# A change to a kernel

A Trainium2 kernel in Tile for eight cores. Each change is traced through the code before it is run; then its result is given, and at the end why.

## The inputs

From the reference program:

~~~python
D_MODEL = 1024
BATCH = 1
SEQ = 1024
DEPTH = 1
GRID_W = 64
CTX_LEN = 256
MIX_WIDTH = D_MODEL
FOURIER_HEAD_DIM = 64
FOURIER_WIDTH = MIX_WIDTH // 4
FOURIER_HEADS = FOURIER_WIDTH // FOURIER_HEAD_DIM
SSD_WIDTH = MIX_WIDTH - FOURIER_WIDTH
SSD_HEAD_DIM = 64
SSD_HEADS = SSD_WIDTH // SSD_HEAD_DIM
SSD_GROUPS = 4
SSD_STATE = 128
GROUP_STATE = SSD_GROUPS * SSD_STATE
CONV_WIDTH = 3
CHUNK = 128
D_FF = 2816
N_MOD = 9
MACARON_WEIGHT = 0.5
EPS = 1e-6
CONV_DIM = GROUP_STATE + SSD_WIDTH + GROUP_STATE
PROJ_WIDTH = FOURIER_WIDTH + SSD_WIDTH + CONV_DIM + 2 * SSD_HEADS
kernel_name = 'hybrid_fourier_ssd_dit_layer'
_drawn_inputs = setup_float32
def setup_float32(seed: int = 0) -> dict:
    key = jax.random.key(0)
    ks = iter(jax.random.split(key, 32))
    f32 = jnp.float32
    L = DEPTH
    def normal(shape, scale=1.0):
        return scale * jax.random.normal(next(ks), shape, f32)
    def gain(shape):
        return 1.0 + 0.1 * jax.random.normal(next(ks), shape, f32)
    d = {}
    d['x'] = normal((BATCH, SEQ, D_MODEL))
    d['c'] = normal((BATCH, D_MODEL))
    d['ctx'] = normal((BATCH, CTX_LEN, D_MODEL))
    d['c_ctx'] = normal((D_MODEL,))
    d['ada_w'] = normal((L, D_MODEL, N_MOD * D_MODEL), D_MODEL ** -0.5)
    d['ada_b'] = normal((L, N_MOD * D_MODEL), 0.02)
    d['ffn1_norm_pre'] = gain((L, D_MODEL))
    d['ffn1_norm_post'] = gain((L, D_MODEL))
    d['ffn1_w_gate'] = normal((L, D_MODEL, D_FF), D_MODEL ** -0.5)
    d['ffn1_w_up'] = normal((L, D_MODEL, D_FF), D_MODEL ** -0.5)
    d['ffn1_w_down'] = normal((L, D_FF, D_MODEL), D_FF ** -0.5)
    d['mix_norm_pre'] = gain((L, D_MODEL))
    d['mix_norm_post'] = gain((L, D_MODEL))
    d['w_in'] = normal((L, D_MODEL, PROJ_WIDTH), D_MODEL ** -0.5)
    d['fourier_w'] = normal((L, FOURIER_HEADS, FOURIER_HEAD_DIM, FOURIER_HEAD_DIM), FOURIER_HEAD_DIM ** -0.5)
    d['conv_w'] = normal((L, CONV_WIDTH, CONV_DIM), CONV_WIDTH ** -0.5)
    d['conv_b'] = normal((L, CONV_DIM), 0.02)
    dt_init = jnp.exp(jax.random.uniform(next(ks), (L, 2, SSD_HEADS), f32, math.log(1e-3), math.log(1e-1)))
    d['dt_bias'] = dt_init + jnp.log(-jnp.expm1(-dt_init))
    d['a_log'] = jnp.log(jax.random.uniform(next(ks), (L, 2, SSD_HEADS), f32, 1.0, 16.0))
    d['d_skip'] = gain((L, SSD_HEADS))
    d['ssd_norm'] = gain((L, SSD_WIDTH))
    d['w_out'] = normal((L, MIX_WIDTH, D_MODEL), MIX_WIDTH ** -0.5)
    d['ffn2_norm_pre'] = gain((L, D_MODEL))
    d['ffn2_norm_post'] = gain((L, D_MODEL))
    d['ffn2_w_gate'] = normal((L, D_MODEL, D_FF), D_MODEL ** -0.5)
    d['ffn2_w_up'] = normal((L, D_MODEL, D_FF), D_MODEL ** -0.5)
    d['ffn2_w_down'] = normal((L, D_FF, D_MODEL), D_FF ** -0.5)
    return d
def setup_float32(seed=0):
    import zlib
    import numpy as np
    out = dict(_drawn_inputs(seed))
    spreads = {}
    factors = {'ctx': 4.456, 'c_ctx': 2.676, 'conv_b': 5.161, 'd_skip': 4.935}
    for name, (base, spread) in spreads.items():
        noise = np.random.default_rng([zlib.crc32(name.encode()), seed]).standard_normal(out[name].shape)
        drawn = base * np.exp(spread * noise) if base else spread * noise
        out[name] = jnp.asarray(drawn.astype(out[name].dtype))
    for name, factor in factors.items():
        out[name] = (out[name] * factor).astype(out[name].dtype)
    return out
def setup_inputs():
    return {k: jnp.asarray(v).astype(jnp.bfloat16) for k, v in setup_float32(0).items()}
~~~

## The kernel

This version passes the check below. Parts that the changes do not touch are left out, as marked.

~~~python
import contextlib
import numpy as np
import ml_dtypes
import concourse.bass as bass
from concourse import mybir
BF = mybir.dt.bfloat16
F32 = mybir.dt.float32
ACT = mybir.ActivationFunctionType
ALU = mybir.AluOpType
G8 = [list(range(8))]
ORD = {mybir.EngineType.PE, mybir.EngineType.Activation, mybir.EngineType.DVE, mybir.EngineType.SP}
NX = 130
NCX = 34
NT = NX + NCX
EPS = 1e-6
RING = 20
NEG = -1.0e9
def input_shard_spec():
    r8 = ("core_a", "core_b", "hbm")
    return {"ada_w": (None, r8, None), "c": (None, r8), "c_ctx": (r8,)}
def _consts():
    i = np.arange(128)
    t, l = i[:, None], i[None, :]
    eye = np.eye(128)
    u = (t <= l) * 1.0
    lo = (t >= l) * 1.0
    us = (t < l) * 1.0
    ls = (t > l) * 1.0
    mf = np.where(t > l, NEG, 0.0)
    mb = np.where(t < l, NEG, 0.0)
    ang = 2 * np.pi * np.outer(np.arange(64), np.arange(64)) / 64.0
    c2 = np.kron(np.eye(2), np.cos(ang)) / 256.0
    s2 = np.kron(np.eye(2), -np.sin(ang)) / 256.0
    shared = np.concatenate([eye, u, lo, us, ls, -u, -lo, mf, mb, c2, s2], axis=1)
    percore = np.zeros((8, 128, 2048 + 4 + 36 + 64 + 4), np.float32)
    scan = np.zeros((8, 16, 192), np.float32)
    k8 = np.arange(8)
    for r in range(8):
        j = np.arange(1024)[:, None]
        ll = r * 128 + np.arange(128)[None, :]
        a = 2 * np.pi * ((j * ll) % 1024) / 1024.0
        tab = np.stack([np.cos(a), np.sin(a)], axis=1)
        tab = tab.reshape(8, 128, 2, 128).transpose(1, 0, 2, 3).reshape(128, 2048)
        percore[r, :, :2048] = tab
        percore[r, :, 2048:2052] = [1.0 * (r > 0), 1.0 * (r < 7), 1.0 * (r > 0), 1.0 * (r < 7)]
        sel = np.zeros((128, 36))
        if r > 0:
            sel[32 + 2 * (r - 1) + 1, 0] = 1
            sel[48 + 2 * (r - 1) + 1, 2] = 1
        if r < 7:
            sel[32 + 2 * (r + 1), 1] = 1
            sel[48 + 2 * (r + 1), 35] = 1
        for q in range(32):
            sel[q, 3 + q] = 1
        percore[r, :, 2052:2088] = sel
        fwd = r < 4
        gt = (k8[:, None] > k8[None, :]) * 1.0
        lt = (k8[:, None] < k8[None, :]) * 1.0
        after, before = (gt, lt) if fwd else (lt, gt)
        ax = np.concatenate([np.repeat(after, 8, axis=1), np.ones((8, 64))], axis=1)
        ac = np.concatenate([np.zeros((8, 64)), np.repeat(after, 8, axis=1)], axis=1)
        bx = np.repeat(before, 8, axis=1)
        scan[r, 0::2] = np.concatenate([ax, bx], axis=1)
        scan[r, 1::2] = np.concatenate([ac, np.ones((8, 64))], axis=1)
        m = np.full((2, 8, 8, 8, 8), NEG)
        for mm in range(8):
            m[1, :, mm, :, mm] = 0.0
            for jj in range(8):
                src = range(jj) if fwd else range(jj + 1, 8)
                for ii in src:
                    m[0, ii, mm, jj, mm] = 0.0
        percore[r, :, 2088:2152] = m.reshape(128, 64)
        percore[r, 96:, 2152] = 1
        percore[r, 0, 2153] = 1
        percore[r, 1, 2154] = 1
    return shared.astype(ml_dtypes.bfloat16), percore.astype(ml_dtypes.bfloat16), scan.astype(np.float32)
def kernel(tc, ins, outs):
    nc = tc.nc
    out = outs[0]
    sh_np, pc_np, sc_np = _consts()
    d_sh = nc.inline_tensor(sh_np, name="shconst")
    d_pc = nc.inline_tensor(pc_np, name="pcconst")
    d_sc = nc.inline_tensor(sc_np, name="scconst")
    pid = nc.sync.partition_id()
    vpid = nc.vector.partition_id()
    with (
        contextlib.ExitStack() as es,
        tc.sbuf_pool(name="const", bufs=1) as cp,
        tc.sbuf_pool(name="wg", bufs=1) as wpool,
        tc.sbuf_pool(name="act", bufs=1) as ap_,
        tc.psum_pool(name="ps", bufs=1) as pp,
    ):
        _ms = es.enter_context(tc.manual_schedule(engines=ORD))
        def sb(shape, dt, name, bufs=1, tag=None):
            return ap_.tile(shape, dt, name=name, tag=tag or name, bufs=bufs)
        def ps(shape, name, dt=F32, tag=None, bufs=2):
            return pp.tile(shape, dt, name=name, tag=tag or name, bufs=bufs)
        rows = lambda ap: ap.rearrange("(r p) -> r p", p=128)
        cvec = cp.tile([128, 2], BF, name="cvec")
        nc.sync.dma_start(out=cvec[:, 0:1], in_=ins["c"][0].rearrange("(p o) -> p o", o=1))
        nc.scalar.dma_start(out=cvec[:, 1:2], in_=ins["c_ctx"][:].rearrange("(p o) -> p o", o=1))
        awx = sb([128, 6144], BF, "awx", tag="bigA")
        awb = sb([128, 3072], BF, "awb", tag="bigB")
        nc.sync.dma_start(out=awx[:, 0:2048], in_=ins["ada_w"][0][:, 0:2048])
        sh = cp.tile([128, 11 * 128], BF, name="sh")
        nc.scalar.dma_start(out=sh[:, 0:128], in_=d_sh[:, 0:128])
        IDN, U, L, US, LS, NU, NL, MF, MB, C2, S2 = (sh[:, i * 128:(i + 1) * 128] for i in range(11))
        xr = sb([128, 1024], BF, "xr", tag="cat")
        nc.sync.dma_start(out=xr[:], in_=ins["x"][0, bass.ds(pid * 128, 128), :])
        xc = sb([64, 1024], BF, "xc", tag="orow")
        nc.sync.dma_start(out=xc[0:32, :], in_=ins["ctx"][0, bass.ds(pid * 32, 32), :])
        nc.scalar.dma_start(out=xc[32:48, :], in_=ins["x"][0].rearrange("(c r) d -> c r d", r=128)[:, 0:128:127, :])
        nc.scalar.dma_start(out=xc[48:64, :], in_=ins["ctx"][0].rearrange("(c r) d -> c r d", r=32)[:, 0:32:31, :])
        v1 = cp.tile([80, 128], BF, name="v1")
        nc.scalar.dma_start(out=v1[0:72, :], in_=rows(ins["ada_b"][0]))
        nc.scalar.dma_start(out=v1[72:80, :], in_=rows(ins["ffn1_norm_pre"][0]))
        pc = cp.tile([128, 2156], BF, name="pc")
        nc.sync.dma_start(out=pc[:, 2048:2156], in_=d_pc[bass.ds(pid, 1), :, 2048:2156].rearrange("o p f -> p (o f)"))
        CT = pc[:, 0:2048].rearrange("p (i s l) -> p i s l", i=8, s=2)
        HM = pc[:, 2048:2052]
        SEL = pc[0:64, 2052:2088]
        SMASK = pc[:, 2088:2152]
        CMASK, E0, E1 = pc[:, 2152:2153], pc[0:2, 2153:2154], pc[0:2, 2154:2155]
        v3 = cp.tile([40, 128], BF, name="v3")
        v2 = cp.tile([48, 128], BF, name="v2")
        rowv = cp.tile([128, 1852], BF, name="rowv")
        nc.gpsimd.memset(rowv[:], 0.0)
        scn = cp.tile([16, 192], F32, name="scn")
        fw = cp.tile([128, 2, 128], BF, name="fw")
        nc.gpsimd.memset(fw[:], 0.0)
        def ada_load(t0, nt):
            dst = awb[:] if t0 == 16 else awx[:, 2048:6144]
            nc.sync.dma_start(out=dst, in_=ins["ada_w"][0][:, t0 * 128:(t0 + nt) * 128])
        late = []
        def small(o, i):
            late.append(lambda: nc.sync.dma_start(out=o, in_=i))
        for j, n in enumerate(["ffn1_norm_post", "mix_norm_pre", "mix_norm_post", "ffn2_norm_pre", "ffn2_norm_post"]):
            small(v3[8 * j:8 * j + 8, :], rows(ins[n][0]))
        small(v2[0:42, :], ins["conv_w"][0].rearrange("k (t p) -> (k t) p", p=128))
        small(v2[42:48, :], rows(ins["ssd_norm"][0]))
        small(rowv[0:1, 0:1792], ins["conv_b"][0:1, :])
        small(rowv[0:1, 1792:1816], ins["dt_bias"][0:1].rearrange("o a b -> o (a b)"))
        small(rowv[0:1, 1816:1840], ins["a_log"][0:1].rearrange("o a b -> o (a b)"))
        small(rowv[0:1, 1840:1852], ins["d_skip"][0:1, :])
        small(scn[:], d_sc[bass.ds(pid, 1), :, :].rearrange("o p f -> p (o f)"))
        for pr in range(2):
            for hh in range(2):
                small(fw[64 * hh:64 * hh + 64, pr, 64 * hh:64 * hh + 64], ins["fourier_w"][0, 2 * pr + hh])
        chain = []
        DEP = mybir.DependencyInfo(mybir.DependencyClass.Sync, mybir.DependencyReason.DATA)
        gate = []
        def stream(out_, in_, depth):
            ins_ = nc.sync.dma_start(out=out_, in_=in_)
            ins_ = getattr(ins_, "ins", ins_)
            if gate:
                tc.add_manual_dep(ins_, gate.pop(), DEP)
            if depth and len(chain) >= depth:
                tc.add_manual_dep(ins_, chain[-depth].name, DEP)
            chain.append(ins_)
        def load_cols(w, c0, width, depth=0):
            t = wpool.tile([128, 8, 256], BF, name="wgt", tag="wg", bufs=RING)
            stream(t[:, :, 0:width], w[:, c0:c0 + width].rearrange("(k p) n -> p k n", p=128), depth)
            return t
        def load_down(w, q, depth=0):
            ts = []
            for f0 in (0, 8, 16):
                n = min(8, 22 - f0)
                t = wpool.tile([128, 8, 256], BF, name="wdt", tag="wg", bufs=RING)
                stream(t[:, 0:n, :], w[f0 * 128:(f0 + n) * 128, q * 256:(q + 1) * 256].rearrange("(k p) n -> p k n", p=128), depth)
                ts.append(t)
            return ts
        def load_ffn(pre, depth=0, hook=None):
            g, u = [], []
            for i in range(11):
                g.append(load_cols(ins[pre + "_w_gate"][0], i * 256, 256, depth))
                if hook:
                    hook(2 * i)
                u.append(load_cols(ins[pre + "_w_up"][0], i * 256, 256, depth))
                if hook:
                    hook(2 * i + 1)
            dn = []
            for q in range(4):
                dn.append(load_down(ins[pre + "_w_down"][0], q, depth))
                if hook:
                    hook(22 + q)
            return g, u, dn
        sc = cp.tile([128, 2], BF, name="sc")
        nc.scalar.activation(sc[:], cvec[:], ACT.Silu)
        mhalf = cp.tile([128, 1], F32, name="mhalf")
        nc.vector.memset(mhalf[:], -0.5)
        onesb = cp.tile([128, 512], BF, name="onesb")
        nc.vector.memset(onesb[:], 1.0)
        ones = onesb[:, 0:128]
        onesm = cp.tile([128, 1], BF, name="onesm")
        nc.vector.memset(onesm[:], 1.0 / 1024.0)
        mods = cp.tile([128, 72, 2], F32, name="mods")
        v1t = cp.tile([128, 128], F32, name="v1t")
        v2t = cp.tile([128, 48], F32, name="v2t")
        def ada_part(t0, nt, name, tag):
            pa = ps([128, 32, 2], "pa", tag="s", bufs=1)
            for t in range(nt):
                nc.tensor.matmul(pa[:, t, :], lhsT=(awb if t0 == 16 else awx)[:, (t + 16 * (t0 == 40)) * 128:(t + 1 + 16 * (t0 == 40)) * 128], rhs=sc[:],
                                 start=True, stop=True, skip_group_check=True)
            mine = cp.tile([128, 2 * nt], F32, name="mine" + name)
            mc = nc.vector.tensor_copy(mine[:], pa[:, 0:nt, :].rearrange("p t v -> p (t v)"))
            allp = sb([128, 8, 2 * nt], F32, "allp" + name, tag=tag)
            with tc.collective(replica_groups=G8, shared_outs=[allp[:]], sems=1) as cc:
                inc = cc.remote_dma_broadcast_einops(allp[:], mine[:], remote_sem=cc.sems[0], repeat="R p f -> S p R f")
                trig = cc.last_trigger
                cc.wait_inc(cc.sems[0], inc, acquire=[allp[:]])
            mv = mods[:, t0:t0 + nt, :]
            def finish():
                nc.vector.tensor_reduce(out=mv.rearrange("p t v -> p (t v)"), in_=allp[:].rearrange("p r f -> p f r"), axis=mybir.AxisListType.X, op=ALU.add)
                nc.vector.tensor_tensor(mv, mv, v1t[:, t0:t0 + nt].unsqueeze(2).to_broadcast([128, nt, 2]), op=ALU.add)
            return finish, getattr(mc, "ins", mc)
        def scale_vec(mi, gi, name):
            t = cp.tile([128, 8, 2], F32, name=name)
            nc.vector.scalar_tensor_tensor(t[:], mods[:, mi * 8:mi * 8 + 8, :], 1.0,
                                           v1t[:, gi:gi + 8].unsqueeze(2).to_broadcast([128, 8, 2]),
                                           op0=ALU.add, op1=ALU.mult)
            return t
        def gate_vec(mi, gi, w, name):
            t = cp.tile([128, 8, 2], F32, name=name)
            nc.vector.scalar_tensor_tensor(t[:], mods[:, mi * 8:mi * 8 + 8, :], w,
                                           v1t[:, gi:gi + 8].unsqueeze(2).to_broadcast([128, 8, 2]),
                                           op0=ALU.mult, op1=ALU.mult)
            return t
        pt2 = ps([128, 512], "pt2", tag="g")
        nc.tensor.matmul(pt2[:, 0:80], lhsT=v1[:], rhs=IDN[0:80, 0:80], start=True, stop=True)
        nc.vector.tensor_copy(v1t[:, 0:80], pt2[:, 0:80])
        fin_a, trig_a = ada_part(0, 16, "a", "gy")
        def hook(i):
            if i == 0:
                gate.append(trig_a.name)
            elif i == 5:
                ada_load(16, 24)
            if i >= 2 and late:
                late.pop(0)()
# ... lines 239 to 246 left out
        ms0b = sb([128, 2], BF, "ms0b")
        nc.gpsimd.tensor_tensor(ms0b[:], ms0[:], mhalf[:, 0:1].to_broadcast([128, 2]), op=ALU.pow)
        XT = sb([128, 8, NT], BF, "XT", bufs=2, tag="X2")
        for q in range(3):
# ... lines 251 to 271 left out
        def ssq_mm(p, sq, k, n):
            m = n // 2
            for b in range(2):
                nc.tensor.matmul(p[0:m, b:b + 1], lhsT=sq[:, k, b * m:b * m + m], rhs=onesm[:],
                                 start=(k == 0 and b == 0), stop=(k == 7), skip_group_check=True)
        def affine_k(h, xn, k, A, bi, groups):
            g = None
            for (c0, c1, v) in groups:
                a, s_ = A[:, k, v:v + 1], mods[:, bi * 8 + k, v:v + 1]
                if v == 1 and k not in (3, 7):
                    g = nc.gpsimd.tensor_scalar(h[:, k, c0:c1], xn[:, k, c0:c1], a, s_, op0=ALU.mult, op1=ALU.add)
                    g = getattr(g, "ins", g)
                elif v == 0 and k % 2 == 0:
                    nc.scalar.activation(h[:, k, c0:c1], xn[:, k, c0:c1], ACT.Identity, scale=a, bias=s_)
                else:
                    nc.vector.tensor_scalar(h[:, k, c0:c1], xn[:, k, c0:c1], a, s_, op0=ALU.mult, op1=ALU.add)
            return g
        def warm(n):
            p = ps([128, 512], "warm", tag="u")
            for _ in range(n):
                nc.tensor.matmul(p[:], lhsT=onesb[:, 0:128], rhs=onesb[:], start=True, stop=True, skip_group_check=True)
        def post_pre(ydts, X, sX, Gt, A, bi, groups):
# ... lines 294 to 298 left out
            def sums(k):
                for j, src in enumerate((sq[:, k, :], prods[:, 0, k, :], prods[:, 1, k, :])):
                    for b in range(2):
                        nc.tensor.matmul(p[0:m, 2 * j + b:2 * j + b + 1], lhsT=src[:, b * m:b * m + m], rhs=onesm[:],
                                         start=(k == 0 and j == 0 and b == 0), stop=(k == 7), skip_group_check=True)
# ... lines 304 to 318 left out
            nc.vector.tensor_scalar(ms[:], st6[:, 0:2], EPS, None, op0=ALU.add)
            nc.gpsimd.tensor_tensor(r12[:, 0:2], ms[:], mhalf[0:m, 0:1].to_broadcast([m, 2]), op=ALU.pow)
            t1 = sb([82, 2], F32, "t1")
            nc.vector.tensor_tensor(t1[:], st6[:, 2:4], r12[:, 0:2], op=ALU.mult)
# ... lines 323 to 326 left out
            nc.vector.tensor_copy(rb12[:, 0:2], r12[:, 0:2])
            nc.gpsimd.tensor_tensor(rb12[:, 2:4], t1[:], mhalf[0:m, 0:1].to_broadcast([m, 2]), op=ALU.pow)
            rbs = []
            for i in range(2):
# ... lines 331 to 335 left out
                warm((5, 3)[i])
                rbs.append(rb[:].unsqueeze(1).to_broadcast([128, 2, NT]))
            X2 = sb([128, 8, NT], BF, "X2", bufs=2)
            xn = sb([128, 8, NT], BF, "xn", bufs=1, tag="sq")
# ... lines 340 to 344 left out
            for q in range(4):
                s2 = slice(2 * q, 2 * q + 2)
                nc.vector.tensor_tensor(xn[:, s2, :], X2[:, s2, :], rbs[1], op=ALU.mult)
                for k in (2 * q, 2 * q + 1):
                    affine_k(h, xn, k, A, bi, groups)
            return X2, h
        def ffn_up(h, n, gw, uw, between=None, korder=range(8)):
            a = sb([128, 4096], BF, "ffa", tag="A")[:, 0:22 * NT].rearrange("p (f n) -> p f n", f=22)
            for i in range(11):
                pg = ps([128, 2, 256], "pg", tag="g")
                pu = ps([128, 2, 256], "pu", tag="u")
                if i == 0:
                    for j, k in enumerate(korder):
                        for w, p in ((gw[i], pg), (uw[i], pu)):
                            for f in range(2):
                                nc.tensor.matmul(p[:, f, 0:n], lhsT=w[:, k, f * 128:(f + 1) * 128], rhs=h[:, k, 0:n],
                                                 start=(j == 0 and f == 0), stop=(j == 7), skip_group_check=True)
                else:
                    for w, p in ((gw[i], pg), (uw[i], pu)):
                        for f in range(2):
                            for k in range(8):
                                nc.tensor.matmul(p[:, f, 0:n], lhsT=w[:, k, f * 128:(f + 1) * 128], rhs=h[:, k, 0:n],
                                                 start=(k == 0), stop=(k == 7), skip_group_check=True)
                if between:
                    between(i)
                sg = sb([128, 2, NT], BF, "sg", bufs=2)
                nc.scalar.activation(sg[:, :, 0:n], pg[:, :, 0:n], ACT.Silu)
                nc.vector.tensor_tensor(a[:, 2 * i:2 * i + 2, 0:n], pu[:, :, 0:n], sg[:, :, 0:n], op=ALU.mult)
            return a
        def ffn_down(a, n, dw):
            for dt in range(8):
                py = ps([128, 512], "py", tag="d", bufs=3)
                for f in range(22):
                    nc.tensor.matmul(py[:, 0:n], lhsT=dw[dt // 2][f // 8][:, f % 8, (dt % 2) * 128:(dt % 2) * 128 + 128], rhs=a[:, f, 0:n],
                                     start=(f == 0), stop=(f == 21))
                yield py[:, 0:n]
        GR = [(0, NX, 0), (NX, NT, 1)]
        GX = [(0, 128, 0)]
# ... lines 383 to 386 left out
        diag = cp.tile([128, 42, 128], BF, name="diag")
        a24 = cp.tile([128, 48], F32, name="a24")
        dbig = cp.tile([128, 768], BF, name="dbig")
        fm = cp.tile([128, 2, 256], BF, name="fm")
        gb = cp.tile([128, 1024], BF, name="gb")
        sX = cp.tile([82, 2], F32, name="sX")
        E0f = cp.tile([2, 2], F32, name="E0f")
        nc.vector.tensor_copy(E0f[:, 0:1], E0)
        nc.vector.tensor_copy(E0f[:, 1:2], E1)
        def between(i):
# ... lines 397 to 404 left out
            elif i == 6:
# ... lines 406 to 410 left out
                with tc.issue_after(later["pool"]):
                    for j in range(42):
                        nc.gpsimd.tensor_scalar(diag[:, j, :], IDN, v2t[:, j:j + 1], 1.0, op0=ALU.mult, op1=ALU.mult)
            elif i == 8:
                pb = ps([128, 512], "pb", tag="d", bufs=3)
# ... lines 416 to 426 left out
        for c0, wd in [(2816, 24), (2304, 256), (2560, 256), (1536, 256), (1792, 256), (2048, 256), (0, 256), (1024, 256), (1280, 256),
                       (256, 256), (512, 256), (768, 256)]:
            wcol[c0] = load_cols(win, c0, wd, 3)
            if c0 == 2560:
                nc.sync.dma_start(out=sh[:, 128:1408], in_=d_sh[:, 128:1408])
            if c0 == 768:
                ada_load(40, 32)
        wo = [load_cols(ins["w_out"][0], q * 256, 256, 3) for q in range(4)]
        nc.sync.dma_start(out=pc[:, 0:2048], in_=d_pc[bass.ds(pid, 1), :, 0:2048].rearrange("o p f -> p (o f)"))
        g2, u2 = [], []
        def load_gu(i, depth):
            g2.append(load_cols(ins["ffn2_w_gate"][0], i * 256, 256, depth))
            u2.append(load_cols(ins["ffn2_w_up"][0], i * 256, 256, depth))
        for i in range(2):
            load_gu(i, 2)
# ... lines 442 to 452 left out
        def proj(a0, n, eng):
            p = ps([128, 2, 256], "pj", tag="g")
            for a in range(2):
                col = 1024 + (a0 + a) * 128
                for k in range(8):
                    nc.tensor.matmul(p[:, a, 0:n], lhsT=wcol[col - col % 256][:, k, col % 256:col % 256 + 128], rhs=h[:, k, 0:n],
                                     start=(k == 0), stop=(k == 7), skip_group_check=True)
            if eng is nc.scalar:
                nc.scalar.activation(ut[:, a0:a0 + 2, 0:n], p[:, :, 0:n], ACT.Copy)
            else:
                nc.vector.tensor_copy(ut[:, a0:a0 + 2, 0:n], p[:, :, 0:n])
        def mask(t0, t1, ctx):
            for c0, st, m0 in ((0, 129, 0), (130, 33, 2))[0:2 if ctx else 1]:
                nc.vector.tensor_tensor(ut[:, t0:t1, c0:c0 + st + 1:st], ut[:, t0:t1, c0:c0 + st + 1:st],
                                        HM[:, m0:m0 + 2].unsqueeze(1).to_broadcast([128, t1 - t0, 2]), op=ALU.mult)
        def conv_rows(t0, w, win0, m0, brow, dst):
            p = ps([128, 512], "pcv", tag="u")
            nc.tensor.matmul(p[:, 0:w * 128], lhsT=ones, rhs=rowv[:, brow:brow + w * 128],
                             start=True, stop=False, skip_group_check=True)
            for a in range(w):
                for k in range(3):
                    nc.tensor.matmul(p[:, a * 128:(a + 1) * 128], lhsT=ut[:, t0 + a, win0 + k:win0 + k + 128], rhs=diag[:, k * 14 + t0 + a, :],
                                     start=False, stop=(k == 2), skip_group_check=True)
            nc.scalar.activation(dst[m0:128, :], p[m0:128, 0:w * 128], ACT.Silu)
        def conv_cols(t0, brow, dst):
            p = ps([128, 4, 128], "pcv", tag="u")
            for a in range(4):
                nc.tensor.matmul(p[:, a, :], lhsT=rowv[:, brow + a * 128:brow + (a + 1) * 128], rhs=ones,
                                 start=(a == 0), stop=False, skip_group_check=True)
                for k in range(3):
                    nc.tensor.matmul(p[:, a, :], lhsT=diag[:, k * 14 + t0 + a, :], rhs=ut[:, t0 + a, k:k + 128],
                                     start=False, stop=(k == 2), skip_group_check=True)
            nc.scalar.activation(dst[:], p[:], ACT.Silu)
# ... lines 486 to 496 left out
        proj(12, NT, nc.vector)
        mask(10, 14, True)
        pdc = ps([128, 512], "pdc", tag="s", bufs=1)
        d3 = dta[:].rearrange("p (b c) -> p b c", b=2)
# ... lines 501 to 511 left out
        lam = sb([16, 24], F32, "lam")
        with tc.collective(replica_groups=G8, shared_outs=[lam[:]], sems=1) as cc:
            inc = cc.remote_dma_broadcast_einops(lam[:], lam2[:], remote_sem=cc.sems[0], repeat="R p f -> S (R p) f")
            cc.wait_inc(cc.sems[0], inc, acquire=[lam[:]])
        xs = sb([128, 768], BF, "xs")
        xsc = sb([128, 768], BF, "xsc")
# ... lines 518 to 523 left out
        for t in xdc + [brc]:
            nc.gpsimd.memset(t[0:96, :], 0.0)
        rcv = sb([128, 16, 192], BF, "rcv")
        st = [sb([128, 8, 192], BF, "st%d" % i) for i in range(2)]
        def scaled(dst, src, m0, vec, b, eng):
            hv = lambda t: t[m0:128, b * 384:(b + 1) * 384].rearrange("p (h e) -> p h e", e=64)
            eng.tensor_tensor(hv(dst), hv(src), vec[m0:128, 6 * b:6 * b + 6].unsqueeze(2).to_broadcast([128 - m0, 6, 64]), op=ALU.mult)
# ... lines 531 to 544 left out
        allc = sb([128, 8, 64], F32, "allc", tag="prc")
        cm = tc.collective(replica_groups=G8, shared_outs=[rcv[:], pqa[:], allc[:]], sems=3)
        cc = cm.__enter__()
        rinc = []
        def state_send(kind):
            base = 64 if kind == 0 else 0
            rinc.append(cc.remote_dma_broadcast_einops(rcv[base:base + 64, :, :], st[kind][:], remote_sem=cc.sems[0], rearrange="R (n m) S f -> S (R m) n f", sizes={"m": 8}))
            return getattr(cc.last_trigger, "ins", cc.last_trigger)
        proj(4, NT, nc.scalar)
        conv_rows(10, 4, 34, 96, 1280, brc)
        proj(6, NT, nc.vector)
        mask(4, 8, True)
        conv_rows(10, 4, 0, 0, 1280, br)
        conv_rows(4, 3, 34, 96, 512, xsc[:, 0:384])
        conv_rows(4, 3, 0, 0, 512, xs[:, 0:384])
        proj(8, NT, nc.vector)
        mask(8, 10, True)
        for d in range(2):
            scaled(xdc[d], xsc, 96, dec[:, 24 + 12 * d:36 + 12 * d], 0, nc.gpsimd)
        for d in range(2):
            scaled(xd[d], xs, 0, dec[:, 12 * d:12 * d + 12], 0, nc.vector)
        conv_rows(7, 3, 34, 96, 896, xsc[:, 384:768])
        conv_rows(7, 3, 0, 0, 896, xs[:, 384:768])
        for d in range(2):
            scaled(xdc[d], xsc, 96, dec[:, 24 + 12 * d:36 + 12 * d], 1, nc.gpsimd)
        state_mm(0, 0, (nc.scalar, nc.scalar))
        state_mm(1, 0, (nc.scalar, nc.vector))
# ... lines 572 to 590 left out
        trig_x = state_send(1)
        gate.append(trig_x.name)
        for i in range(2, 7):
            load_gu(i, 2)
# ... lines 595 to 598 left out
        proj(2, NX, nc.scalar)
        mask(0, 4, False)
        ppq = ps([128, 2, 256], "ppq", tag="g")
        for a in range(2):
            nc.tensor.matmul(ppq[:, a, :], lhsT=uf[:, a, :], rhs=fm[:, a, :], start=True, stop=True, skip_group_check=True)
        pq = sb([128, 512], BF, "pq")
        nc.vector.tensor_copy(pq[:], ppq[:].rearrange("p a f -> p (a f)"))
        qinc = cc.remote_dma_broadcast_einops(pqa[:], pq[:], remote_sem=cc.sems[1], repeat="R p f -> S p R f")
        pa = ps([128, 32, 2], "pa", tag="s", bufs=1)
        for t in range(32):
            nc.tensor.matmul(pa[:, t, :], lhsT=awx[:, (16 + t) * 128:(17 + t) * 128], rhs=sc[:], start=True, stop=True, skip_group_check=True)
        minec = cp.tile([128, 64], F32, name="minec")
        nc.vector.tensor_copy(minec[:], pa[:].rearrange("p t v -> p (t v)"))
        ainc = cc.remote_dma_broadcast_einops(allc[:], minec[:], remote_sem=cc.sems[2], repeat="R p f -> S p R f")
        cc.wait_inc(cc.sems[0], sum(rinc), acquire=[rcv[:]])
        cc.wait_inc(cc.sems[1], qinc, acquire=[pqa[:]])
        cc.wait_inc(cc.sems[2], ainc, acquire=[allc[:]])
        cm.__exit__(None, None, None)
        lmine = sb([16, 3], F32, "lmine")
        nc.vector.tensor_copy(lmine[:], lam[:, bass.ds(vpid * 3, 3)])
        la = sb([16, 3, 128], F32, "la")
        for j in range(3):
            nc.gpsimd.tensor_scalar(la[:, j, :], scn[:, 0:128], lmine[:, j:j + 1], 1.0, op0=ALU.mult, op1=ALU.mult)
        for d in range(2):
            for b in range(2):
                scaled(xw[d], xs, 0, dtv[:, 12 * d:12 * d + 12], b, nc.gpsimd)
        bt = sb([128, 4, 128], BF, "bt")
        ct = sb([128, 4, 128], BF, "ct")
# ... lines 627 to 632 left out
            for j in range(2 if half == 0 else 1):
                for k in range(8):
                    nc.tensor.matmul(pz[:, j * 256:(j + 1) * 256], lhsT=h[:, k, 1:129], rhs=wcol[256 + c + j * 256][:, k, :],
                                     start=(k == 0), stop=(k == 7), skip_group_check=True)
            wd = 512 if half == 0 else 256
            nc.scalar.activation(zs[:, c:c + wd], pz[:, 0:wd], ACT.Silu)
        nc.scalar.preload_act_table(ACT.Exp)
        pcb = ps([128, 4, 128], "pcb", tag="g")
        for g in range(4):
            nc.tensor.matmul(pcb[:, g, :], lhsT=bt[:, g, :], rhs=ct[:, g, :], start=True, stop=True, skip_group_check=True)
        cb = sb([128, 4, 128], BF, "cb")
        nc.vector.tensor_copy(cb[:], pcb[:])
        psw = ps([128, 3, 64], "psw", tag="s", bufs=1)
        for j in range(3):
            nc.tensor.matmul(psw[:, j, :], lhsT=la[:, j, :], rhs=scn[:, 128:192], start=True, stop=True, skip_group_check=True)
        wm = sb([128, 3, 64], F32, "wm")
        nc.vector.tensor_tensor(wm[:], psw[:], SMASK.unsqueeze(1).to_broadcast([128, 3, 64]), op=ALU.add)
        wsc = sb([128, 3, 64], BF, "wsc")
        nc.scalar.activation(wsc[:], wm[:], ACT.Exp)
        xk = sb([128, 768], BF, "xk")
        nc.vector.tensor_tensor(xk[:], xs[:], dbig[:], op=ALU.mult)
        big = sb([128, 6144], BF, "ssdbig", tag="bigA")
        Mt = big[:, 0:3072].rearrange("p (u j l) -> p u j l", u=8, j=3)
        Ce = big[:, 3072:6144].rearrange("p (u j l) -> p u j l", u=8, j=3)
        hs = sb([128, 8, 3, 64], BF, "hs", tag="st0")
        hprev = sb([128, 8, 192], BF, "hprev", tag="st1")
        order = [0, 4, 1, 5, 2, 6, 3, 7]
        def e_front(u_):
            tri = (U, L)[u_ // 4]
            pe = ps([128, 3, 128], "pe", tag="d", bufs=3)
            for j in range(3):
                nc.tensor.matmul(pe[:, j, :], lhsT=dta[:, u_ * 3 + j:u_ * 3 + j + 1].to_broadcast([128, 128]), rhs=tri,
                                 start=(j == 0), stop=False, skip_group_check=True)
            eb = sb([128, 3, 128], BF, "eb", bufs=2)
            nc.scalar.activation(eb[:], pe[:], ACT.Exp)
            return pe, eb
        def e_back(u_, pe, eb):
            ntri, msk = ((NU, MF), (NL, MB))[u_ // 4]
            nc.tensor.matmul(pe[:], lhsT=ntri, rhs=dta[:, u_ * 3:u_ * 3 + 3].unsqueeze(2).to_broadcast([128, 3, 128]),
                             start=False, stop=False, skip_group_check=True)
            nc.tensor.matmul(pe[:], lhsT=IDN, rhs=msk.unsqueeze(1).to_broadcast([128, 3, 128]), start=False, stop=True, skip_group_check=True)
            ee = sb([128, 3, 128], BF, "ee", bufs=2)
            nc.scalar.activation(ee[:], pe[:], ACT.Exp)
            g = u_ % 4
            nc.vector.tensor_tensor(Ce[:, u_], eb[:], ct[:, g:g + 1, :].to_broadcast([128, 3, 128]), op=ALU.mult)
            nc.vector.tensor_tensor(Mt[:, u_], ee[:], cb[:, g:g + 1, :].to_broadcast([128, 3, 128]), op=ALU.mult)
        def scan():
            for j in range(3):
                p = ps([128, 512], "ph", tag="g")
                for z in range(2):
                    nc.tensor.matmul(p[64 * z:64 * z + 64, :], lhsT=wsc[:, j, :], rhs=rcv[:, 8 * z:8 * z + 8, j * 64:(j + 1) * 64],
                                     start=True, stop=True, skip_group_check=True)
                if j == 1:
                    nc.vector.tensor_copy(hs[:, :, j, :], p[:].rearrange("p (n e) -> p n e", e=64))
                else:
                    nc.scalar.activation(hs[:, :, j, :], p[:].rearrange("p (n e) -> p n e", e=64), ACT.Copy)
            with tc.collective(replica_groups=G8, shared_outs=[hprev[:]], sems=1) as cc:
                inc = 0
                for z in range(2):
                    inc += cc.remote_dma_broadcast_einops(hprev[64 * z:64 * z + 64, :, :], hs[64 * z:64 * z + 64].rearrange("p n h e -> p (n h e)"),
                                                          remote_sem=cc.sems[0], rearrange="R (S m) (n f) -> S (n m) R f", sizes={"m": 8, "n": 8})
                t = getattr(cc.last_trigger, "ins", cc.last_trigger)
                cc.wait_inc(cc.sems[0], inc, acquire=[hprev[:]])
            return t
        prev = None
        for i, u_ in enumerate(order):
            cur = (u_,) + e_front(u_)
            if prev:
                e_back(*prev)
            prev = cur
            if i == 2:
                trig_h = scan()
        e_back(*prev)
        nc.scalar.preload_act_table(ACT.Silu)
        gate.append(trig_h.name)
        for i in range(7, 11):
            load_gu(i, 0)
        d2 = [load_down(ins["ffn2_w_down"][0], q) for q in range(4)]
        py2 = [ps([128, 512], "pyy", tag="u") for _ in range(2)]
        for b in range(2):
            nc.tensor.matmul(py2[b][:, 0:384], lhsT=IDN, rhs=xk[:, b * 384:(b + 1) * 384], start=True, stop=False, skip_group_check=True)
            for hh in range(6):
                hd = b * 6 + hh
                for d in range(2):
                    nc.tensor.matmul(py2[b][:, hh * 64:hh * 64 + 64], lhsT=Mt[:, d * 4 + hd // 3, hd % 3, :], rhs=xw[d][:, hd * 64:hd * 64 + 64],
                                     start=False, stop=False, skip_group_check=True)
        mvc = mods[:, 40:72, :]
        nc.vector.tensor_reduce(out=mvc.rearrange("p t v -> p (t v)"), in_=allc[:].rearrange("p r f -> p f r"), axis=mybir.AxisListType.X, op=ALU.add)
        nc.vector.tensor_tensor(mvc, mvc, v1t[:, 40:72].unsqueeze(2).to_broadcast([128, 32, 2]), op=ALU.add)
        Gtm = gate_vec(5, 96, 1.0, "Gtm")
        A2, Gt2 = scale_vec(7, 104, "A2"), gate_vec(8, 112, 0.5, "Gt2")
        def row_of(vec):
            gdg = sb([128, 8, 128], BF, "gdg", tag="st0")
            nc.vector.tensor_tensor(gdg[:], IDN.unsqueeze(1).to_broadcast([128, 8, 128]), vec[:, :, 0:1].to_broadcast([128, 8, 128]), op=ALU.mult)
            for hf in range(2):
                pgb = ps([128, 512], "pgb", tag="d", bufs=3)
                nc.tensor.matmul(pgb[:], lhsT=ones, rhs=gdg[:, 4 * hf:4 * hf + 4, :], start=True, stop=True, skip_group_check=True)
                nc.scalar.activation(gb[:, hf * 512:(hf + 1) * 512], pgb[:], ACT.Copy)
        gy = sb([128, 768], BF, "gy")
        gsq = sb([128, 768], BF, "gsq")
        gss = [sb([128, 2], F32, "gss%d" % b) for b in range(2)]
        yb = sb([128, 768], BF, "yb")
        cat = sb([128, 8, 128], BF, "cat", tag="cat")
        for b in range(2):
            for hh in range(6):
                hd = b * 6 + hh
                for d in range(2):
                    u_ = d * 4 + hd // 3
                    nc.tensor.matmul(py2[b][:, hh * 64:hh * 64 + 64], lhsT=Ce[:, u_, hd % 3, :], rhs=hprev[:, u_, (hd % 3) * 64:(hd % 3) * 64 + 64],
                                     start=False, stop=(d == 1), skip_group_check=True)
        row_of(Gtm)
        pfo = ps([128, 2, 128], "pfo", tag="g")
        for a in range(2):
            for i in range(8):
                for s in range(2):
                    nc.tensor.matmul(pfo[:, a, :], lhsT=pqa[:, i, a * 256 + s * 128:a * 256 + (s + 1) * 128], rhs=CT[:, i, s, :],
                                     start=(i == 0 and s == 0), stop=(i == 7 and s == 1), skip_group_check=True)
        for b in range(2):
            sl = slice(b * 384, b * 384 + 384)
            nc.vector.tensor_tensor(gy[:, sl], py2[b][:, 0:384], zs[:, sl], op=ALU.mult)
            g0, g1_ = 2 * b * 192, (2 * b + 1) * 192
            nc.scalar.activation(gsq[:, g0:g0 + 192], gy[:, g0:g0 + 192], ACT.Square, accum_out=gss[b][:, 0:1])
            nc.vector.scalar_tensor_tensor(gsq[:, g1_:g1_ + 192], gy[:, g1_:g1_ + 192], 1.0, gy[:, g1_:g1_ + 192], op0=ALU.mult, op1=ALU.mult, accum_out=gss[b][:, 1:2])
            nc.vector.tensor_scalar(gss[b][:], gss[b][:], 1.0 / 192.0, EPS, op0=ALU.mult, op1=ALU.add)
            nc.gpsimd.tensor_tensor(gss[b][:], gss[b][:], mhalf[:, 0:1].to_broadcast([128, 2]), op=ALU.pow)
        nc.scalar.activation(cat[:, 0:2, :], pfo[:], ACT.Copy)
        po = [ps([128, 512], "po", tag="g") for _ in range(2)]
        def outproj(ks, hf):
            for k in ks:
                for c in range(2):
                    nc.tensor.matmul(po[hf][:, c * 256:(c + 1) * 256], lhsT=cat[:, k, :], rhs=wo[2 * hf + c][:, k, :],
                                     start=(k == 0 and c == 0), stop=(k == 7), skip_group_check=True)
        for b in range(2):
            for g in (2 * b, 2 * b + 1):
                nc.vector.tensor_scalar(yb[:, g * 192:(g + 1) * 192], gy[:, g * 192:(g + 1) * 192], gss[b][:, g % 2:g % 2 + 1], None, op0=ALU.mult)
            pyt = ps([128, 3, 128], "pyt", dt=BF, tag="d", bufs=3)
            for t in range(3):
                nc.tensor.transpose(pyt[:, t, :], yb[:, (3 * b + t) * 128:(3 * b + t + 1) * 128], IDN)
            for t in range(3):
                w = v2t[:, 42 + 3 * b + t:43 + 3 * b + t]
                if b == 1:
                    nc.vector.tensor_scalar(cat[:, 2 + 3 * b + t, :], pyt[:, t, :], w, None, op0=ALU.mult)
                else:
                    nc.scalar.activation(cat[:, 2 + 3 * b + t, :], pyt[:, t, :], ACT.Copy, scale=w)
            if b == 0:
                for hf in range(2):
                    outproj(range(0, 5), hf)
            else:
                for hf in range(2):
                    outproj(range(5, 8), hf)
        def row_part(parts, i, ms):
            if i == 0:
                nc.vector.tensor_scalar(ms[:], parts[:, 0:1], 1.0 / 1024.0, EPS, op0=ALU.mult, op1=ALU.add)
            else:
                nc.vector.scalar_tensor_tensor(ms[:], parts[:, i:i + 1], 1.0 / 1024.0, ms[:], op0=ALU.mult, op1=ALU.add)
        def row_rstd(ms):
            r = sb([128, 1], F32, "rr", bufs=2)
            nc.gpsimd.tensor_tensor(r[:], ms[:], mhalf[:, 0:1], op=ALU.pow)
            return r
        ms1, ms2, ms3 = (sb([128, 1], F32, "rms%d" % i) for i in range(3))
        yrow = sb([128, 1024], BF, "yrow", tag="prc")
        xrow = sb([128, 1024], BF, "xrow")
        jk = sb([128, 512], BF, "jk", tag="gsq")
        q1 = sb([128, 2], F32, "q1")
        q2 = sb([128, 2], F32, "q2")
        hs2 = [slice(0, 512), slice(512, 1024)]
        for hf in range(2):
            nc.scalar.activation(jk[:], po[hf][:], ACT.Square, accum_out=q1[:, hf:hf + 1])
        nc.vector.tensor_tensor(yrow[:, 0:512], po[0][:], gb[:, 0:512], op=ALU.mult)
        row_part(q1, 0, ms1)
        row_part(q1, 1, ms1)
        warm(16)
        r1 = row_rstd(ms1)
        nc.vector.tensor_tensor(yrow[:, 512:1024], po[1][:], gb[:, 512:1024], op=ALU.mult)
        for hf in range(2):
            cs = hs2[hf]
            nc.vector.tensor_scalar(yrow[:, cs], yrow[:, cs], r1[:, 0:1], None, op0=ALU.mult)
            nc.vector.tensor_tensor(xrow[:, cs], xar[:, cs], yrow[:, cs], op=ALU.add)
            nc.scalar.activation(jk[:], xrow[:, cs], ACT.Square, accum_out=q2[:, hf:hf + 1])
        row_part(q2, 0, ms2)
        row_part(q2, 1, ms2)
        r2 = row_rstd(ms2)
        xnr = sb([128, 1024], BF, "xnr", tag="yg")
        h = sb([128, 8, NT], BF, "h", bufs=1)
        pts = [ps([128, 4, 128], "pxt", dt=BF, tag="d", bufs=3) for _ in range(2)]
        for hf in range(2):
            nc.vector.tensor_scalar(xnr[:, hf * 512:(hf + 1) * 512], xrow[:, hf * 512:(hf + 1) * 512], r2[:, 0:1], None, op0=ALU.mult)
        for k in range(8):
            nc.tensor.transpose(pts[k // 4][:, k % 4, :], xnr[:, k * 128:(k + 1) * 128], IDN)
        for k in range(8):
            a, s_ = A2[:, k, 0:1], mods[:, 48 + k, 0:1]
            if k < 4:
                nc.scalar.activation(h[:, k, 0:128], pts[0][:, k, :], ACT.Identity, scale=a, bias=s_)
            else:
                nc.vector.tensor_scalar(h[:, k, 0:128], pts[1][:, k - 4, :], a, s_, op0=ALU.mult, op1=ALU.add)
        def between2(i):
            if i == 4:
                row_of(Gt2)
        act2 = ffn_up(h, 128, g2, u2, between2, (0, 4, 1, 5, 2, 6, 3, 7))
        orow = sb([128, 1024], BF, "orow")
        qs = sb([128, 4], F32, "qs")
        jk = sb([128, 256], BF, "jk", tag="gsq")
        for q in range(4):
            py = ps([128, 512], "py", tag="d", bufs=3)
            for f in range(22):
                nc.tensor.matmul(py[:, 0:256], lhsT=act2[:, f, 0:128], rhs=d2[q][f // 8][:, f % 8, :], start=(f == 0), stop=(f == 21))
            nc.scalar.activation(jk[:], py[:, 0:256], ACT.Square, accum_out=qs[:, q:q + 1])
            if q < 3:
                nc.vector.tensor_tensor(yrow[:, q * 256:(q + 1) * 256], py[:, 0:256], gb[:, q * 256:(q + 1) * 256], op=ALU.mult)
            row_part(qs, q, ms3)
        nc.vector.tensor_tensor(yrow[:, 768:1024], py[:, 0:256], gb[:, 768:1024], op=ALU.mult)
        rr = row_rstd(ms3)
        ogb = [wpool.tile([128, 8, 256], BF, name="og", tag="wg", bufs=RING) for _ in range(4)]
        with tc.collective(replica_groups=G8, shared_outs=[o[:] for o in ogb], sems=4) as cc:
            incs = []
            for q in range(4):
                cs = slice(q * 256, (q + 1) * 256)
                nc.vector.scalar_tensor_tensor(orow[:, cs], yrow[:, cs], rr[:, 0:1], xrow[:, cs], op0=ALU.mult, op1=ALU.add)
                og = ogb[q][:]
                incs.append((og, cc.remote_dma_broadcast_einops(og, orow[:, cs], remote_sem=cc.sems[q], repeat="R p f -> S p R f")))
            for q in range(4):
                og, inc = incs[q]
                cc.wait_inc(cc.sems[q], inc, acquire=[og])
                nc.sync.dma_start(out=out[0].rearrange("(r p) d -> p r d", p=128)[:, :, q * 256:(q + 1) * 256], in_=og)
~~~

## The check

Each version is built for the chip and then run in the instruction-level simulator with its race detector on. The run must end, and the outputs must be finite and agree with the reference within bounds. A version can fail by a data race, a semaphore race, a deadlock, NaN or inf, wrong values, a read of memory that it has not written, or a refusal by the build. The simulator fills memory that was never written with NaN and refuses most reads of bytes that still belong to an earlier tile. Tile gives a tile its slot at its first write; tiles of one tag take their slots in the order in which the code first writes them, while other ready work may be reordered; a deadlock over slots is found when the kernel is built.

## Change 1, to the kernel above

~~~diff
--- before.py
+++ after.py
@@ -3,6 +3,7 @@
 import ml_dtypes
 import concourse.bass as bass
 from concourse import mybir
+from concourse.libnrt import PhysicalAddress, get_dma_mask_from_physical, logical_to_physical_core_id
 BF = mybir.dt.bfloat16
 F32 = mybir.dt.float32
 ACT = mybir.ActivationFunctionType
@@ -18,6 +19,14 @@
 def input_shard_spec():
     r8 = ("core_a", "core_b", "hbm")
     return {"ada_w": (None, r8, None), "c": (None, r8), "c_ctx": (r8,)}
+def _to_rank0(arm):
+    node = arm.node_id_4 & 1
+    base = arm.logical - arm.logical % 8
+    ps = arm.pa.phys
+    assert logical_to_physical_core_id(arm.logical, node, trn_type="TRN2") == ps
+    pd = logical_to_physical_core_id(base, node, trn_type="TRN2")
+    mask = get_dma_mask_from_physical(ps, pd)
+    return arm.logical % 8, PhysicalAddress.from_phys(pd), mask, bin(mask).count("1")
 def _consts():
     i = np.arange(128)
     t, l = i[:, None], i[None, :]
@@ -844,13 +853,16 @@
         rr = row_rstd(ms3)
         ogb = [wpool.tile([128, 8, 256], BF, name="og", tag="wg", bufs=RING) for _ in range(4)]
         with tc.collective(replica_groups=G8, shared_outs=[o[:] for o in ogb], sems=4) as cc:
-            incs = []
             for q in range(4):
                 cs = slice(q * 256, (q + 1) * 256)
                 nc.vector.scalar_tensor_tensor(orow[:, cs], yrow[:, cs], rr[:, 0:1], xrow[:, cs], op0=ALU.mult, op1=ALU.add)
-                og = ogb[q][:]
-                incs.append((og, cc.remote_dma_broadcast_einops(og, orow[:, cs], remote_sem=cc.sems[q], repeat="R p f -> S p R f")))
+            for arm in tc.SwitchCoreId([mybir.EngineType.Pool], n=512):
+                r, pa0, mask, n = _to_rank0(arm)
+                for q in range(4):
+                    cc.remote_dma(ogb[q][:, r, :], orow[:, q * 256:(q + 1) * 256], remote_sem=cc.sems[q],
+                                  pid=pa0.pnc, routing_id=pa0.rid, dma_engine_mask=mask)
+                if r == 0:
+                    for q in range(4):
+                        cc.wait_inc(cc.sems[q], 4 * 16 + 4 * 8, acquire=[ogb[q][:]])
             for q in range(4):
-                og, inc = incs[q]
-                cc.wait_inc(cc.sems[q], inc, acquire=[og])
-                nc.sync.dma_start(out=out[0].rearrange("(r p) d -> p r d", p=128)[:, :, q * 256:(q + 1) * 256], in_=og)
+                nc.sync.dma_start(out=out[0].rearrange("(r p) d -> p r d", p=128)[:, :, q * 256:(q + 1) * 256], in_=ogb[q][:])
~~~

### Trace

1. The diff, hunk by hunk.
   - Import hunk: brings in `PhysicalAddress`, `get_dma_mask_from_physical` and `logical_to_physical_core_id`. No buffer is touched.
   - `_to_rank0(arm)`: plain Python. It computes the group's base core, a DMA engine mask from this core to the base core, and a bit count, returned as `n`.
   - Tail hunk, sends: `incs` and the broadcast of each `orow[:, cs]` go. A `tc.SwitchCoreId` on Pool takes their place, with four `cc.remote_dma` per arm into `ogb[q][:, r, :]`.
   - Tail hunk, waits: four `cc.wait_inc(...)` that every core ran become four inside `if r == 0`, with the constant `4 * 16 + 4 * 8`.
   - Tail hunk, stores: `nc.sync.dma_start(out=..., in_=ogb[q][:])` stays outside the switch. Tag "wg", shapes and semaphores `cc.sems[0..3]` keep their names.

2. The helper. `base = arm.logical - arm.logical % 8` gives 0 for logical cores 0 to 7, so `pd` is the physical core of logical 0 in each of their arms. `r` is 0, 1, ..., 7. The assert compares the arm's physical id with the mapping at `node = arm.node_id_4 & 1`; whether it holds for every arm traced depends on the library, which is not printed. No finding rests on it.

3. Shapes of the sends. `ogb[q]` is [128, 8, 256] BF, so `ogb[q][:, r, :]` is [128, 256]. `orow[:, q * 256:(q + 1) * 256]` is [128, 256] BF. For q=0 the source is columns 0 to 255, for q=2 columns 512 to 767, for q=3 columns 768 to 1023. Eight senders fill planes 0 to 7 of core 0's tile, disjoint from each other. The old einops `"R p f -> S p R f"` placed sender R at the same plane, so core 0's layout is as before, and the store's `"(r p) d -> p r d"` matches it. Both ends are SBUF, legal for a DMA.

4. Is `orow` complete before it is sent? The four `scalar_tensor_tensor` on `nc.vector` write all 1024 columns before the switch in program order, and Tile tracks the read after write from Vector to Pool. Tile schedules the switch block as one unit, after all four.

5. The count. Does each semaphore on core 0 gain 96 exactly? Each q gets one send from each of the eight cores, 8 sends per semaphore. The constant supposes four of them post 16 and four post 8, so 64 + 32 = 96. The helper computes the real bit count, `bin(mask).count("1")`, but `n` is never used afterwards. If the masks had other widths, the wait would either never end or end early. The mask function's result is not printed, and the split into four and four is the kind of pattern that core placement could give. The suspicion stays open without a printed line against it; the verdict does not rest on it.

6. Semaphores on the other cores. Core 5, say, sends with `pid=pa0.pnc`, so its data and its increment go to core 0. On cores 1 to 7 `cc.sems[q]` gets no increment and no wait: 0 at the end. No core hangs on a wait here, since the wait is skipped where the increments are missing.

7. The removed waits. The old loop ran `cc.wait_inc(cc.sems[q], inc, acquire=[og])` on all eight cores, and it was paired with a broadcast that landed data in `ogb[q]` on all eight. Both went for seven cores. What went with them is not only an order but the writer itself.

8. Who writes `ogb[q]` before the store reads it, core by core?
   - Core 0: arm r=0 sends its own plane, arms 1 to 7 on the peers send planes 1 to 7, and the wait for 96 precedes the store. All eight planes are written, if step 5's count is right.
   - Core 1: its arm runs four `remote_dma`, all to core 0. No core names core 1 as destination. No wait runs. Then the store loop, which stands at the level of the `with`, outside `for arm` and outside `if r == 0`, issues four DMAs reading `ogb[0]` to `ogb[3]` whole.
   - Core 4 and core 7: the same, with r=4 and r=7.

   So on seven cores [128, 8, 256] of each of four tiles is read with no write to it under that name.

9. What lies in those bytes? The tiles take slots of tag "wg" with `bufs=RING`, 20 slots. FFN2 streams 22 gate and up tiles and 12 down tiles through that ring, after FFN1, `win` and `wo` tiles. The four slots that `og` gets therefore held weight tiles on each core. On cores 1 to 7 the bytes are an earlier tile's weights, or are marked as not yet written for the new tile. Could they be legal to read? The simulator refuses most reads of bytes that still belong to an earlier tile, and nothing on those cores writes the new tile. Declaring `shared_outs=[o[:] for o in ogb]` promises that a peer writes them; on these cores no peer does. The store is thus a read of foreign data on every schedule.

10. Could the unwritten cores be harmless because only core 0's output counts? Even so the DMA itself is a read executed on cores 1 to 7, and it is refused where it happens. If it were let through, `out` on those cores would get old weights in place of results, which differ from the reference if those outputs are compared.

11. Ordering on core 0 between the wait in the arm and `nc.sync.dma_start`. The wait's `acquire=[ogb[q][:]]` names the tile within the switch, and the SP store depends on that access. A conditional block is scheduled as one unit, so the store follows it. No separate race shows in the printed lines.

12. The remaining neighbours. No PSUM or Pool compute is added, and the `gpsimd` pow for `rr` precedes the Vector writes. Whether the builder accepts `remote_dma` inside a `SwitchCoreId` arm under `manual_schedule`, or `n=512` as its size, the Trainium skill does not say. The parts left out (`between`, `post_pre`, `state_mm`) do not touch `ogb`.

13. Weighing. The certain fault is step 8: seven of eight cores store four tiles that nothing on their side or any peer's side wrote. It needs no particular timing. Step 5's count and step 12's builder acceptance are only possible faults. The forecast is that the run is stopped at the output store on a core other than 0, by a read of bytes still holding an earlier tile's data. The main way this could turn out otherwise is that such reads on cores 1 to 7 go unnoticed and only core 0's result is compared.

Verdict before the run: it reads memory that it has not written, or goes out of bounds (chance of passing: 23 in 100).

### Result

The version read memory that it had not written, or went out of bounds.

~~~text
concourse.bass_interp.WorkerFailure: Worker process crashed during simulation: 2 (exit code 1), 3 (exit code 1), 4 (exit code 1)
Worker 2 raised RuntimeError: Attempt to read data for sbuf tensor og_2687 (id: 249) accessed memory that's potentially conflicting with
- wgt_1887 (line 170, id: 190)
(The other workers' errors are in this exception's `raised`, and on stderr.)
~~~

## Trying a fix

Steps 8 and 9 found this: worker 2 reads og_2687, one of the `ogb` tiles, at the unconditional store, over bytes of wgt_1887, a "wg" ring tile. Workers 3 and 4 also crashed, their messages cut. Only the r == 0 arm may store, from Pool, the switch's only engine.

~~~diff
--- before.py
+++ after.py
@@ -865,4 +865,3 @@
                     for q in range(4):
                         cc.wait_inc(cc.sems[q], 4 * 16 + 4 * 8, acquire=[ogb[q][:]])
-            for q in range(4):
-                nc.sync.dma_start(out=out[0].rearrange("(r p) d -> p r d", p=128)[:, :, q * 256:(q + 1) * 256], in_=ogb[q][:])
+                        nc.gpsimd.dma_start(out=out[0].rearrange("(r p) d -> p r d", p=128)[:, :, q * 256:(q + 1) * 256], in_=ogb[q][:])
~~~

Cores 1 to 7 no longer read `ogb`; on core 0 each Pool store in the arm waits for its semaphore to gain 96, after all eight planes land. Three risks remain: the count 96 rests on unprinted masks, the builder must take a local Pool DMA inside the arm, and `out` stays unwritten on seven cores, which fails if their outputs are compared. Together they leave the pass somewhat more likely than not. Chance of passing: 66 in 100.

The patched version passed the check.

The run confirms that with core 0 alone storing, the check passes, and that a local Pool DMA in the arm builds; the patched version was not run on a chip. The patch cures the fault. It gives up the SP queue for the stores and leaves `out` unwritten on seven cores. "Only the r == 0 arm may store, from Pool" is too strict: adding SP to the switch's engines might allow `nc.sync` there, untested.

## Why change 1 failed

Under the check, most reads of a receive buffer on a core pass only if some core writes it there. The check's text gives the rule: most reads of bytes that still belong to an earlier tile are refused. Before the change the `"R p f -> S p R f"` broadcast filled `ogb[q]` on all eight cores, and the acquire made each core's store wait for it.

The patched version passed with `out` never written on cores 1 to 7, so likely only core 0's `out` counts.

On a chip nothing faults: by the code, the seven cores of the failing version would store leftover weight bytes, and core 0 is unaffected.

The trace in hindsight. The forecast was right, and step 8 decided it, with step 9 naming the slot sharing.

Step 6's "since the wait is skipped" misdescribes `cc.wait_inc`: by default it executes nothing and declares a count, which here the store waits for. Arms 1 to 7 declare none, though after the join the largest total governs, with the join padding the others. So step 6's "0 at the end" and step 8's "No wait runs" are false too: on cores 1 to 7 of the failing version the join adds 96 to each semaphore, and the store waits for that count, which brings no data. Step 6's finding of no hang stands.

Step 5's 96 for each semaphore is left unrefuted: the patched version keeps that count and passed. The same pass settles step 12's doubt about `remote_dma` in an arm and `n=512`. It also bears on step 10: `out` stays unwritten on seven cores there, so their outputs likely do not count. Step 2 rested on an unprinted library, without consequence.

To carry over. When a broadcast to all cores becomes sends to fewer cores, list every core that still reads the receive buffer, in an arm or after the join, and ask who writes those bytes there.
